# A change to a kernel

A Trainium2 kernel in raw Bass. Each change is traced through the code before it is run; then its result is given, and at the end why.

## The inputs

From the reference program:

~~~python
D_MODEL = 2048
BATCH = 1
SEQ = 512
DEPTH = 2
GRID_W = 64
HEAD_DIM = 128
A_HEADS = 8
A_KV_HEADS = 2
B_HEADS = 4
B_Q_LORA = 512
B_KV_LORA = 256
B_NOPE = 128
B_ROPE = 64
B_V = 128
C_HEADS = 4
WIN_ROWS = 8
WIN_COLS = 16
D_MIX = A_HEADS * HEAD_DIM + B_HEADS * B_V + C_HEADS * HEAD_DIM
Q_BLOCK = 128
ROPE_THETA = 10000.0
NORM_EPS = 1e-6
IN_SPLITS = (
    A_HEADS * HEAD_DIM,
    A_KV_HEADS * HEAD_DIM,
    A_KV_HEADS * HEAD_DIM,
    A_HEADS * HEAD_DIM,
    B_Q_LORA,
    B_KV_LORA,
    B_ROPE,
    B_HEADS * B_V,
    C_HEADS * HEAD_DIM,
    C_HEADS * HEAD_DIM,
    C_HEADS * HEAD_DIM,
    C_HEADS * HEAD_DIM,
)
D_IN = sum(IN_SPLITS)
D_MIX_2 = D_MODEL
EPS = 1e-6
SWA_HEAD_DIM = 64
SWA_HEADS = D_MIX_2 // 2 // SWA_HEAD_DIM
SWA_KV_HEADS = 4
SWA_GROUP = SWA_HEADS // SWA_KV_HEADS
SWA_WIDTH = SWA_HEADS * SWA_HEAD_DIM
SWA_KV_WIDTH = SWA_KV_HEADS * SWA_HEAD_DIM
WINDOW = 128
ROT_DIM = SWA_HEAD_DIM // 4
ROPE_THETA_2 = 500000.0
SG_GROUPS = 8
def setup_inputs(seed=0):
    out = dict(first_inputs(seed))
    for name, value in second_inputs(seed + 1).items():
        if name != "x":
            out[name + "_2"] = value
    return out
def setup_inputs(seed=0):
    import zlib
    import numpy as np
    out = dict(_drawn_inputs(seed))
    spreads = {}
    factors = {'b_mod_2': 4.894,
     'g_post_2': 4.7,
     'swa_sinks_2': 37.338,
     'sg_b_2': 4.845,
     'sg_ln_g_2': 8.0,
     'sg_ln_b_2': 47.18,
     'gla_b_gate_2': 6.691,
     'gla_norm_g_2': 5.774}
    for name, (base, spread) in spreads.items():
        noise = np.random.default_rng([zlib.crc32(name.encode()), seed]).standard_normal(out[name].shape)
        drawn = base * np.exp(spread * noise) if base else spread * noise
        out[name] = __import__('jax').numpy.asarray(drawn.astype(out[name].dtype))
    for name, factor in factors.items():
        out[name] = (out[name] * factor).astype(out[name].dtype)
    return out
~~~

## The kernel

This version passes the check below. Parts that the changes do not touch are left out, as marked.

~~~python
from contextlib import ExitStack
import numpy as np
import concourse.bass as bass
from concourse import mybir
F32 = mybir.dt.float32
F32R = mybir.dt.float32r
I32 = mybir.dt.int32
ALU = mybir.AluOpType
ACT = mybir.ActivationFunctionType
AX = mybir.AxisListType
P = 128
SEQ = 512
TT = SEQ // P
DM = 2048
KC = DM // P
PW = 512
ND = KC // 2
RS, RH = 2, 4
NOUT = DM // PW
NIN, NIN2 = 12, 11
NINS = NIN, NIN2
NP, NP2 = NIN + NOUT, NIN2 + NOUT
EPS = 1e-6
HD = 128
# ... lines 25 to 27 left out
DIN1 = 5952
# ... lines 29 to 35 stand in the diff
RPB_R, RPB_C = 15, 31
RPB_P = 2 * GRID_W - 1
GM = 14
MASKED = -1e30
S_H, S_KV, S_D, ROT = 16, 4, 64, 16
# ... lines 41 to 46 stand in the diff
GELU_A, GELU_B = 0.044715, 0.7978845608028654
class Count:
    def __init__(self, sem, per, credit=0):
        self.sem, self.per, self.credit = sem, per, credit
        self.made = 0
    def at(self, blk, l, n):
        return l * self.per[blk] + (self.credit + n + (2 * self.per[0] if blk else 0))
    def next(self):
        self.made += 1
        return self.sem
    def now(self, blk, l):
        return self.at(blk, l, self.made)
# ... lines 59 to 82 left out
    band = np.where((dist >= 0) & (dist < P), 0.0, -MASKED)
    band = band.astype(np.float32)
# ... lines 85 to 90 left out
        half = CHUNK >> (n + 1)
# ... lines 92 to 100 left out
def build(nc, io, only_first=False):
    with ExitStack() as ctx:
# ... lines 103 to 107 left out
        def sb(name, shape, dt=F32, at=None):
            size = int(np.prod(shape[1:])) * 4
            offset = place[0] if at is None else at
            t = nc.alloc_sbuf_tensor_at(name, shape, dt, offset=offset, align_bytes=4)
            if at is None:
                sb_at[name] = offset
                place[0] += size
                assert place[0] <= base + arena_bytes, (name, place[0] - base)
            return t
# ... lines 117 to 120 left out
        Y = sb("Y", [P, TT, DM])
# ... lines 122 to 130 left out
        ident = sb("ident", [P, P])
# ... lines 132 to 141 left out
        nmx = sb("nmx", [P, 4, 2])
        sm = sb("sm", [P, 4])
        ri = sb("ri", [P, 4, 2])
        wmod_at = sb_at["wmod"]
        band = sb("band", [P, 2 * P], at=wmod_at)
        sinks = sb("sinks", [P, S_H], at=wmod_at + 1024)
# ... lines 148 to 150 left out
        pos_f = sb("pos_f", [P, TT], at=wmod_at + 2128)
        freq = sb("freq", [P, ROT // 2], at=wmod_at + 2144)
        bias_c = sb("bias_c", [P, SG_G], at=wmod_at + 2176)
# ... lines 154 to 164 stand in the diff
            names = "abcd"[:len(shape)]
            v = of[:, first:first + size]
            if len(shape) == 1:
                return v
            return v.rearrange(f"p ({' '.join(names)}) -> p {' '.join(names)}",
                               **{n: s for n, s in zip(names, shape)})
        xs = view(0, TT, DM)
        probs = view(PP, 4, SEQ)
        probsT = view(PP + 2048, 4, SEQ)
        tanh_tmp = view(ZT, 2, PW)
        rpb_pad = view(ZV, RPB_P)
        bank = [ctx.enter_context(nc.psum_tensor(f"bank{i}", [P, 512], F32)) for i in range(8)]
        LIN, JOB, OUTB, SCORE, TURN = bank[0:4], bank[0:2], bank[2:4], bank[4:6], bank[6:8]
# ... lines 178 to 183 stand in the diff
        mod_dram = nc.dram_tensor("mod_rows", (2, 3 * DM), F32, kind="Internal").ap()
        x_dram = io["out"].rearrange("o (t p) d -> p (o t) d", p=P)
        x_in = io["x"].rearrange("o (t p) d -> p (o t) d", p=P)
        def sem(name):
            return ctx.enter_context(nc.semaphore(name))
        def count(name, per1, per2=None, credit=0):
            return Count(sem(name), (per1, per1 if per2 is None else per2), credit)
# ... lines 191 to 201 left out
        w_used = count("w_used", NP * (ND - 1), NP2 * (ND - 1), credit=RH - 1)
        lin_done = count("lin_done", NP * TT, NP2 * TT, credit=1)
        lin_free = [count(f"lin_free{t}", NP, NP2, credit=1) for t in range(TT)]
# ... lines 205 to 220 stand in the diff
        XS_READY, A_READY, BTM_READY, QPE_READY = 0, 8, 9, 10
# ... lines 222 to 261 left out
        dve_link = count("dve_link", DVE_LINKS1, DVE_LINKS2)
        aside = {}
        def apart(eng):
            if eng not in aside:
                aside[eng] = sem(f"aside{len(aside)}")
            eng.sem_inc(aside[eng], 1)
# ... lines 268 to 286 left out
        def tok(t):
            return slice(t * P, (t + 1) * P)
# ... lines 289 to 296 left out
        BR_A = dict(name="A", first=16, heads=A_H, scores=scores_a,
# ... lines 298 to 300 left out
        def turn_job(srcs, width, dst, scale=1.0):
            return ("turn", srcs, width, dst, scale)
        def mm_job(groups, n, dst, scale=1.0):
# ... lines 304 to 318 left out
        JOBS_B2 = [mm_job([(cqT[:, r, tok(t)], wuq_h[:, r, :, B_NOPE:]) for r in range(4)], B_H * B_ROPE,
# ... lines 320 to 324 left out
                  [mm_job([(ckvT[:, r, tok(t)], wukv_h[:, r, :, B_NOPE:]) for r in range(2)], SEQ, v_b[:, t, :])
                   for t in range(TT)]
        JOBS_B3 = [turn_job([qpe[:, t, h * B_ROPE:(h + 1) * B_ROPE] for t in range(TT)], B_ROPE, qpT[0:B_ROPE, h, :])
# ... lines 328 to 349 stand in the diff
        gelu_tmp = view(ZT, TT * PW)
        qk_g, vv_g = view(ZV, TT, 2, G_H * G_DK), view(ZK, TT, G_H * G_DV)
        gate_w, gate_b, gla_g = view(PP + 3136, 256), view(PP + 3392, 256), view(PP + 3648, G_DV)
# ... lines 353 to 371 left out
        JOBS_QC = [turn_job([qc_g[:, 2 * pr + i, tok(hp)] for i in range(2) for hp in range(2)], P,
                            qcT[:, 2 * pr:2 * pr + 2, :, :].rearrange("p t h n -> p (t h n)")) for pr in range(2)]
        @block.sync
        def _(sp):
# ... lines 376 to 463 left out
            with sp.Fori(0, 2) as l:
# ... lines 465 to 481 left out
                with sp.Fori(3, 7) as p:
                    for j in range(ND):
# ... lines 484 to 490 stand in the diff
                spread(ln_b, io["sg_ln_b_2"][one, :], sg_in)
# ... lines 492 to 516 left out
        def _(pe):
# ... lines 518 to 549 left out
            def job(blk, l, n, jb):
# ... lines 551 to 557 left out
                else:
                    for r, (lhs, rhs) in enumerate(parts):
                        mm = pe.matmul(JOB[n % 2][0:lhs.shape[-1], 0:width], lhs, rhs, start=(r == 0), stop=(r == len(parts) - 1))
                mm.then_inc(job_done.sem, 1)
            def score(blk, l, br, i):
                u = br["first"] + i
# ... lines 564 to 586 stand in the diff
                n = 4 * br["heads"]
# ... lines 588 to 596 left out
                pe.wait_ge(fin_done.sem, fin_done.at(blk, l, br["first"] + n))
# ... lines 598 to 616 left out
            with pe.Fori(0, 2) as l:
# ... lines 618 to 629 left out
                pe.wait_ge(job_ev.sem, job_ev.at(0, l, BR_C["j0"] + 8))
# ... lines 631 to 664 left out
                pe.wait_ge(job_ev.sem, job_ev.at(0, l, n))
                attention(0, l, BR_B)
                panel(0, l, NIN, src=Y, n0=KC)
# ... lines 668 to 673 stand in the diff
                    mm = pe.matmul(OUTB[n % 2][:, c:c + w], lhs, rhs, start=True, stop=True)
                mm.then_inc(ajob_done.sem, 1)
            def decay_sums(l, n, level, pr):
                ajob(l, n, [(gsum[:, level, :], la[:, 2 * pr + i, :], i * 256, 256) for i in range(2)])
            def level_turns(l, g, level, t):
# ... lines 679 to 683 left out
                for w in range(2):
                    for hp in range(2):
                        src = qk_g[:, t, w, tok(hp)] if level == LEVELS else qke[:, s % 2, t % 2, w, tok(hp)]
                        mm = pe.transpose(TURN[g % 2][:, tok(2 * w + hp)], src, ident[:, :])
                mm.then_inc(gt_done.sem, 1)
# ... lines 689 to 695 stand in the diff
                    for e in range(2):
                        half = slice(e * G_DK, (e + 1) * G_DK)
                        mm = pe.matmul(LEVEL[g % 2][e][:, tok(hp)], qkT[half, g % 2, 2 + hp, :], qkT[half, g % 2, hp, :],
# ... lines 699 to 705 stand in the diff
                pe.wait_ge(sg_in.sem, sg_in.at(1, l, 96))
                for pr in range(2):
                    pe.wait_ge(job_ev.sem, job_ev.at(1, l, n + 1 + pr + 1 - 2))
# ... lines 709 to 711 left out
                    mm.then_inc(job_done.sem, 1)
                pe.wait_ge(gla_in.sem, gla_in.at(1, l, 32))
                pe.wait_ge(prep.sem, prep.at(1, l, LA_READY + 1))
                for n_, (level, pr) in enumerate(((CUM, 0), (CUM, 1), (TAIL, 0), (TAIL, 1))):
                    decay_sums(l, n_, level, pr)
                ajob(l, 4, [(la[:, t, tok(hp)], gsum[:, CUM, CHUNK - 1:P:CHUNK], hp * 8 + 2 * t, 2)
# ... lines 718 to 728 stand in the diff
                            h = 2 * hp + e
                            mm = pe.matmul(JOB[c % 2][e * G_DK:(e + 1) * G_DK, tok(hp)],
                                           kt_g[half, t, h * G_DK:(h + 1) * G_DK], vv_g[half, t, tok(h)],
                                           start=True, stop=True)
                    mm.then_inc(job_done.sem, 1)
# ... lines 734 to 736 left out
                for g in range(len(order) + 1):
# ... lines 738 to 743 left out
                                decay_sums(l, 5 + k, k % LEVELS, k // LEVELS)
# ... lines 745 to 751 stand in the diff
                    apart(pe)
                    for h in range(G_H):
                        hp, e = h // 2, h % 2
# ... lines 755 to 762 left out
            with pe.Fori(0, 2) as l:
                pe.wait_ge(small_in.sem, small_in.at(1, l, 96))
                pe.wait_ge(lin_free[0].sem, lin_free[0].at(1, l, 0))
                job(1, l, 0, turn_job([rows[0:88, :]], P, None))
                pe.wait_ge(job_ev.sem, job_ev.at(1, l, 1))
                panel(1, l, 0, src=xs)
                apart(pe)
                with pe.Fori(1, 7) as p:
# ... lines 771 to 784 stand in the diff
                banks_free(l, NIN2, 1)
# ... lines 786 to 797 stand in the diff
                pe.wait_ge(prep.sem, prep.at(1, l, Y_READY + 1))
                panel(1, l, NIN2, src=Y, n0=KC)
# ... lines 800 to 803 left out
        def _(act):
# ... lines 805 to 826 left out
            def take_copy(dst, width=PW, blk=0):
                def go(l, p):
# ... lines 829 to 834 stand in the diff
                    for t in range(TT):
                        act.wait_ge(lin_done.sem, lin_done.at(blk, l, p * TT + t + 1))
                        if t >= 2:
                            act.wait_ge(lin_free[t - 2].sem, lin_free[t - 2].at(blk, l, p + 1))
                        act.activation(tanh_tmp[:, t % 2, :], LIN[t][:, :], ACT.Tanh, scale=0.5)\
                           .then_inc(tanh_done.sem, 1)
# ... lines 841 to 859 left out
                def go(k):
                    act.wait_ge(xp_done.sem, xp_done.at(blk, l, n0 + k + 1))
                    s = scale if isinstance(scale, float) else scale[:, k:k + 1]
                    act.activation(act_hi[:, k, :], XP[k % 4][:, :], ACT.Copy, scale=s).then_inc(xp_hi.sem, 1)
                return go
            def turned_mod(l):
                def go(k):
                    act.wait_ge(xp_done.sem, xp_done.at(1, l, k + 1))
                    act.wait_ge(xp_free.sem, xp_free.at(1, l, k + 1 - 2))
                    act.activation(turn_tmp[:, k % 2, :], XP[k % 4][:, :], ACT.Identity, scale=cols[:, k:k + 1],
                                   bias=cols[:, KC + k:KC + k + 1]).then_inc(xp_hi.sem, 1)
                return go
            def exp(blk, l, br, i):
                u = br["first"] + i
                act.wait_ge(max_done.sem, max_done.at(blk, l, u + 1))
                act.wait_ge(turn_done.sem, turn_done.at(blk, l, u + 1 - 4))
                kw = dict(bias=nmx[:, u % 4, 1:2])
                if br["name"] == "A":
# ... lines 878 to 894 stand in the diff
                for i in range(n + 2):
                    if i >= 2:
# ... lines 897 to 902 stand in the diff
                    act.wait_ge(sq_done.sem, sq_done.at(blk, l, TT + (p - NINS[blk]) * TT + t - 1))
                    act.wait_ge(lin_done.sem, lin_done.at(blk, l, p * TT + t + 1))
                    act.activation((mprod, macc)[t % 2][:, :], LIN[t][:, :], ACT.Square,
                                   accum_out=ss[:, bass.ds(TT + t * NOUT + p - NINS[blk], 1)]).then_inc(sq_done.sem, 1)
            act.sem_inc(exp_done.sem, exp_done.credit)
# ... lines 908 to 938 left out
            def sines(l):
                def go(j):
                    if j == 5:
                        act.wait_ge(angles_done.sem, angles_done.at(1, l, 1))
                        act.activation(rot[:, 1, :, :], rtmp[:, 2, :, :], ACT.Sin).then_inc(rot_done.sem, 1)
                        act.activation(rot[:, 0, :, :], rtmp[:, 3, :, :], ACT.Sin).then_inc(rot_done.sem, 1)
                return go
# ... lines 946 to 988 left out
            with act.Fori(0, 2) as l:
                square_sums(1, l)
# ... lines 991 to 1003 stand in the diff
                def cg_high(j):
                    if j == 3:
                        act.wait_ge(cg_in.sem, cg_in.at(1, l, 16))
                        act.activation(cgw_hi[:, :, :], cgw[:, :, :], ACT.Copy).then_inc(cg_hi.sem, 1)
# ... lines 1008 to 1017 left out
        def _(dve):
# ... lines 1019 to 1041 left out
            def take_copy(dst, width=PW, blk=0):
                def go(l, p):
# ... lines 1044 to 1049 stand in the diff
                    for t in range(TT):
                        dve.wait_ge(tanh_done.sem, tanh_done.at(blk, l, n(p) * TT + t + 1))
                        dve.scalar_tensor_tensor(out=Y[:, t, bass.ds(ycol(p), PW)], in0=tanh_tmp[:, t % 2, :], scalar=1.0,
                                                 in1=LIN[t][:, :], op0=ALU.add, op1=ALU.mult)\
                           .then_inc(lin_free[t].sem, 1)
# ... lines 1055 to 1081 left out
                def go(k):
                    dve.wait_ge(xp_hi.sem, xp_hi.at(blk, l, n0 + k + 1))
                    s = scale if isinstance(scale, float) else scale[:, k:k + 1]
                    dve.scalar_tensor_tensor(out=act_lo[:, k, :], in0=XP[k % 4][:, :], scalar=s,
                                             in1=act_hi[:, k, :].bitcast(F32), op0=ALU.mult, op1=ALU.subtract)\
                       .then_inc(xp_free.sem, 1)
                return go
            def turned_mod(l):
                def go(k):
                    dve.wait_ge(xp_hi.sem, xp_hi.at(1, l, k + 1))
                    dve.tensor_copy(act_hi[:, k, :], turn_tmp[:, k % 2, :]).then_inc(dve_link.next(), 1)
                    dve.wait_ge(dve_link.sem, dve_link.now(1, l))
                    dve.tensor_tensor(act_lo[:, k, :], turn_tmp[:, k % 2, :], act_hi[:, k, :].bitcast(F32), ALU.subtract)\
                       .then_inc(xp_free.sem, 1)
                return go
# ... lines 1097 to 1107 left out
            def row_max(blk, l, br, i):
# ... lines 1109 to 1112 left out
                if br["name"] == "C":
                    bias = g_c[:, h, 6 - 2 * t:14 - 2 * t, :].rearrange("p m k -> p (m k)")
                    apart(dve)
                    dve.tensor_tensor_reduce(s, s, bias, 1.0, 3.0e38, ALU.add, ALU.min, nm).then_inc(max_done.sem, 1)
                elif br["name"] == "A":
# ... lines 1118 to 1139 stand in the diff
                dve.scalar_tensor_tensor(out=y, in0=OUTB[u % 2][:, 0:dv], scalar=ri[:, u % 4, 0:1], in1=y,
                                         op0=ALU.mult, op1=ALU.mult).then_inc(fin_done.sem, 1)
            def attention(blk, l, br, early=None):
                n = 4 * br["heads"]
                for i in range(n + 3):
                    if early and i % 4 == 0 and i < n:
                        early(i // 4)
                    if i < n:
                        row_max(blk, l, br, i)
                    if i >= 3:
                        finish(blk, l, br, i - 3)
# ... lines 1151 to 1208 left out
                def go(j):
                    if j < 6:
                        a_sums(l, j - 2)
                    elif j == 6:
                        rsqrt(0, l, TT * (A_H + A_KV), HD)
                        dve.tensor_scalar(rsq[:, :, :], rs[:, 0:40].rearrange("p (t h) -> p t h", t=TT)[:, :, 0:A_H],
                                          SC_A, None, ALU.mult).then_inc(dve_link.next(), 1)
                    else:
                        a_rope(l, 0)
                return go
            def a_between2(l):
                def go(j):
                    if j < 5:
                        a_rope(l, j - 1)
# ... lines 1223 to 1299 left out
                dve.wait_ge(job_ev.sem, job_ev.at(0, l, BR_B["j0"] + 11))
# ... lines 1301 to 1323 left out
            def angles(l):
# ... lines 1325 to 1327 left out
                def go(j):
# ... lines 1329 to 1349 left out
                       .then_inc(dve_link.next(), 1)
# ... lines 1351 to 1356 stand in the diff
                dve.wait_ge(rot_done.sem, rot_done.at(1, l, 2))
# ... lines 1358 to 1392 left out
            def norm_between(l):
# ... lines 1394 to 1423 left out
                                done.then_inc(dve_link.next(), 1)
# ... lines 1425 to 1462 stand in the diff
                dve.wait_ge(soft_act.sem, soft_act.at(1, l, 2))
# ... lines 1464 to 1470 left out
                for n in range(2):
                    dve.wait_ge(ajob_ev.sem, ajob_ev.at(1, l, 2 + n + 1))
# ... lines 1473 to 1488 stand in the diff
                                                       scalar=decay[:, hp, c:c + 1], in1=JOB[c % 2][:, tok(hp)],
                                                       op0=ALU.mult, op1=ALU.add)
                        if hp == 0:
                            ins.then_inc(dve_link.next(), 1)
# ... lines 1493 to 1555 left out
            with dve.Fori(0, 2) as l:
# ... lines 1557 to 1561 left out
                dve.tensor_tensor(cols[:, 16:32], cols[:, 16:32], cols[:, 48:64], ALU.add).then_inc(dve_link.next(), 1)
                dve.tensor_scalar(bias_c[:, :], cols[:, 80:88], 0.5, None, ALU.mult).then_inc(dve_link.next(), 1)
                dve.wait_ge(dve_link.sem, dve_link.now(1, l))
                dve.scalar_tensor_tensor(out=cols[:, 0:16], in0=cols[:, 32:48], scalar=1.0, in1=cols[:, 0:16],
                                         op0=ALU.add, op1=ALU.mult).then_inc(dve_link.next(), 1)
# ... lines 1567 to 1589 stand in the diff
                panel(1, l, 10, take_copy(lambda t, p: vv_g[:, t, :], blk=1), between=norm_between(l))
                for t in range(TT):
                    dve.wait_ge(lin_free[t].sem, lin_free[t].at(1, l, NIN2))
# ... lines 1593 to 1671 left out
def kernel(**inputs):
# ... lines 1673 to 1677 left out
    band, freq, sums, masks = tables_2()
    arrays |= {"rope_a": rope_a, "rope_b": rope_b, "near_mask": near, "band": band, "freq": freq,
               "gla_sums": sums, "gla_masks": masks}
    io = {name: nc.dram_tensor(f"in_{name}", a.shape, mybir.dt.from_np(a.dtype), kind="ExternalInput").ap()
          for name, a in arrays.items()}
    io["out"] = nc.dram_tensor("out_0", (1, SEQ, DM), F32, kind="ExternalOutput").ap()
# ... lines 1684 to 1686 left out
~~~

## The check

Each version is built for the chip and then run in the instruction-level simulator with its race detector on. The run must end, and the outputs must be finite and agree with the reference within bounds. A version can fail by a data race, a semaphore race, a deadlock, NaN or inf, wrong values, a read of memory that it has not written, or a refusal by the build. The simulator fills memory that was never written with NaN and refuses most reads of bytes that still belong to an earlier tile.

## Change 1, to the kernel above

~~~diff
--- before.py
+++ after.py
@@ -29,7 +29,7 @@
 A_Q0, B_CQ0, B_CKV0, B_G0, C_Q0 = 0, 2560, 3072, 3392, 3904
 B_CKV_W = B_KV + B_ROPE
 LEAD = 2
-DVE_LINKS1, DVE_LINKS2 = 236, 334
+DVE_LINKS1, DVE_LINKS2 = 236, 302
 SC_A, SC_B, SC_C = HD ** -0.5, (B_NOPE + B_ROPE) ** -0.5, HD ** -0.5
 Y_B, Y_C = 1024, 1536
 UNITS = 64
@@ -41,6 +41,7 @@
 S_SC = S_D ** -0.5
 SG_G, SG_C = 8, 64
 G_H, G_DK, G_DV, G_RANK, CHUNK = 4, 64, 128, 16, 64
+PAIRS = S_H // 2 * TT
 LEVELS = 6
 CUM, TAIL = LEVELS, LEVELS + 1
 SU0, CG0, Z0 = 1536, 3584, 3600
@@ -154,11 +155,10 @@
         bnst = sb("bnst", [P, TT, 6], at=wmod_at + 2208)
         mv = sb("mv", [P, TT, 2], at=wmod_at + 2304)
         decay = sb("decay", [P, 2, 8], at=wmod_at + 2336)
-        es = sb("es", [P, 4], at=wmod_at + 2400)
+        sums_s = sb("sums_s", [P, 4, 2], at=wmod_at + 2400)
         cgw = sb("cgw", [P, KC, G_RANK], at=wmod_at + 2432)
         cgw_hi = sb("cgw_hi", [P, KC, G_RANK], F32R, at=sb_at["mprod"])
         cgw_lo = sb("cgw_lo", [P, KC, G_RANK], F32R, at=sb_at["mprod"] + 4 * KC * G_RANK)
-        den = sb("den", [P, 4], at=wmod_at + 2416)
         PP, ZQ, ZT, ZK, ZV = 0, 4096, 8192, 10240, 12288
         def view(first, *shape, of=zone):
             size = int(np.prod(shape))
@@ -178,6 +178,7 @@
         PAST = [bank[0:2], bank[6:8]]
         LEVEL = [bank[4:6], bank[0:2]]
         XP = bank[4:8]
+        PAIR_SCORE, PAIR_TURN, PAIR_OUT, PAIR_JOB = [bank[2:4], bank[4:6]], bank[6], [bank[7], bank[1]], bank[0]
         MSUM = bank[7]
         rpb_dram = nc.dram_tensor("rpb_pad", (2 * C_H * RPB_R, RPB_P), F32, kind="Internal").ap()
         g_dram = nc.dram_tensor("rpb_tiles", (2, P, C_H, GM, GRID_W), F32, kind="Internal").ap()
@@ -205,16 +206,16 @@
         xp_done = count("xp_done", 2 * KC)
         xp_hi = count("xp_hi", 2 * KC)
         xp_free = count("xp_free", 2 * KC, credit=4)
-        J1, J2 = 46, 39
+        J1, J2 = 46, 29
         job_done = count("job_done", J1, J2)
         job_ev = count("job_ev", J1, J2, credit=2)
-        score_done = count("score_done", UNITS)
-        max_done = count("max_done", UNITS)
-        exp_done = count("exp_done", UNITS, credit=2)
-        turn_done = count("turn_done", UNITS, credit=4)
-        pt_done = count("pt_done", UNITS, credit=2)
-        pv_done = count("pv_done", UNITS, credit=4)
-        fin_done = count("fin_done", UNITS, credit=2)
+        score_done = count("score_done", UNITS, PAIRS)
+        max_done = count("max_done", UNITS, 2 * PAIRS)
+        exp_done = count("exp_done", UNITS, PAIRS, credit=2)
+        turn_done = count("turn_done", UNITS, PAIRS, credit=4)
+        pt_done = count("pt_done", UNITS, PAIRS, credit=2)
+        pv_done = count("pv_done", UNITS, PAIRS, credit=4)
+        fin_done = count("fin_done", UNITS, PAIRS, credit=2)
         sq_done = count("sq_done", TT + TT * NOUT, TT + TT * NOUT)
         tanh_done = count("tanh_done", 16, 16)
         prep = count("prep", 15, 18, credit=TT)
@@ -328,22 +329,20 @@
                    for h in range(B_H)]
         assert 1 + len(JOBS_C + JOBS_AK + JOBS_AQ + JOBS_B1 + JOBS_B2 + JOBS_B3) == J1
         q_s, kv_s = view(ZQ, TT, S_H * S_D), view(ZV, TT, 2 * S_KV * S_D)
-        qT_s, kT_s = view(ZT, 4, SEQ), view(ZK, S_KV, SEQ)
+        def by_pairs(ap):
+            return ap.rearrange("p (r g d) -> p g r d", r=4, g=2)
         def keys_of(n):
             return [n] if n == 0 else [n - 1, n]
-        def scores_s(h, n):
-            ks = keys_of(n)
-            return [(qT_s[0:S_D, h % 4, tok(n)], kT_s[0:S_D, h // 4, ks[0] * P:(ks[-1] + 1) * P])]
-        BR_S = dict(name="S", first=0, heads=S_H, scores=scores_s, y=0, j0=1, blk=1,
-                    v=lambda h, kt: kv_s[:, kt, (S_KV + h // 4) * S_D:(S_KV + h // 4 + 1) * S_D])
-        def tiles_of(br, i):
-            return keys_of(i % 4) if br["name"] == "S" else list(range(TT))
-        def dv_of(br):
-            return S_D if br["name"] == "S" else HD
-        JOBS_SK = [turn_job([kv_s[:, t, g * S_D:(g + 1) * S_D] for t in range(TT)], S_D, kT_s[0:S_D, g, :])
-                   for g in range(S_KV)]
-        JOBS_SQ = [turn_job([q_s[:, t, h * S_D:(h + 1) * S_D] for t in range(TT)], S_D, qT_s[0:S_D, h % 4, :], -S_SC)
-                   for h in range(S_H)]
+        qT_p, kT_p = view(ZT, 4, SEQ), view(ZK, 2, SEQ)
+        probs_p, probsT_p = view(PP, 3, 2, 2 * P + 4), view(PP + 2048, 4, SEQ)
+        SINK = 2 * P
+        J_KT, J_QT = 1, 3
+        def pair_heads(hp):
+            return 8 * (hp // 4) + hp % 4, 8 * (hp // 4) + 4 + hp % 4
+        def turned_pair(n):
+            if n < J_QT:
+                return kv_s, n - J_KT, kT_p[:, n - J_KT, :]
+            return q_s, n - J_QT, qT_p[:, (n - J_QT) % 4, :]
         u_g, v_g = view(ZQ, TT, PW), view(ZQ + 2048, TT, PW)
         sg_wt, sg_wT = view(PP, SG_G, P), view(PP + 1024, SG_G, P)
         ln_g, ln_b = view(PP + 2048, PW), view(PP + 2560, PW)
@@ -484,7 +483,7 @@
                         double(1, l, p, j, io["w_in_2"], (p - 3) * PW + Z0)
                 for j in range(ND):
                     double(1, l, 7, j, io["w_in_2"], SU0)
-                sp.wait_ge(fin_done.sem, fin_done.at(1, l, UNITS))
+                sp.wait_ge(fin_done.sem, fin_done.at(1, l, PAIRS))
                 apart(sp)
                 sp.dma_start(sg_wt, io["sg_w_2"][one].rearrange("o g t s -> t (o g) s")).then_inc(sg_in.sem, 16)
                 spread(ln_g, io["sg_ln_g_2"][one, :], sg_in)
@@ -564,23 +563,23 @@
                 pe.wait_ge(exp_done.sem, exp_done.at(blk, l, u + 1 - 2))
                 parts = br["scores"](i // 4, i % 4)
                 for r, (lhs, rhs) in enumerate(parts):
-                    mm = pe.matmul(SCORE[u % 2][:, 0:P * len(tiles_of(br, i))], lhs, rhs, start=(r == 0),
+                    mm = pe.matmul(SCORE[u % 2][:, 0:P * len(range(TT))], lhs, rhs, start=(r == 0),
                                    stop=(r == len(parts) - 1))
                 mm.then_inc(score_done.sem, 1)
             def turn(blk, l, br, i):
                 u = br["first"] + i
                 pe.wait_ge(exp_done.sem, exp_done.at(blk, l, u + 1))
                 pe.wait_ge(pt_done.sem, pt_done.at(blk, l, u + 1 - 2))
-                for kt in range(len(tiles_of(br, i))):
+                for kt in range(len(range(TT))):
                     mm = pe.transpose(TURN[u % 2][:, tok(kt)], probs[:, u % 4, tok(kt)], ident[:, :])
                 mm.then_inc(turn_done.sem, 1)
             def pv(blk, l, br, i):
                 u = br["first"] + i
                 pe.wait_ge(pt_done.sem, pt_done.at(blk, l, u + 1))
                 pe.wait_ge(fin_done.sem, fin_done.at(blk, l, u + 1 - 2))
-                tiles = tiles_of(br, i)
+                tiles = range(TT)
                 for n, kt in enumerate(tiles):
-                    mm = pe.matmul(OUTB[u % 2][:, 0:dv_of(br)], probsT[:, u % 4, tok(n)], br["v"](i // 4, kt),
+                    mm = pe.matmul(OUTB[u % 2][:, 0:HD], probsT[:, u % 4, tok(n)], br["v"](i // 4, kt),
                                    start=(n == 0), stop=(n == len(tiles) - 1))
                 mm.then_inc(pv_done.sem, 1)
             def attention(blk, l, br, early=None):
@@ -668,6 +667,59 @@
                 apart(pe)
                 with pe.Fori(NIN + 1, NP) as p:
                     panel(0, l, p)
+            def pair_job(l, n):
+                x, c, _ = turned_pair(n)
+                pe.wait_ge(job_ev.sem, job_ev.at(1, l, n))
+                apart(pe)
+                for t in range(TT):
+                    mm = pe.transpose(PAIR_JOB[:, tok(t)], x[:, t, tok(c)], ident[:, :])
+                mm.then_inc(job_done.sem, 1)
+            def pair_score(l, i):
+                hp, n = i // 4, i % 4
+                ks = keys_of(n)
+                w = P * len(ks)
+                pe.wait_ge(exp_done.sem, exp_done.at(1, l, i + 1 - 2))
+                for e in range(2):
+                    half = slice(e * S_D, (e + 1) * S_D)
+                    mm = pe.matmul(PAIR_SCORE[i % 2][e][:, SINK - w:SINK], qT_p[half, hp % 4, tok(n)],
+                                   kT_p[half, hp // 4, ks[0] * P:(ks[-1] + 1) * P], start=True, stop=True)
+                mm.then_inc(score_done.sem, 1)
+            def pair_turn(l, i):
+                nk = len(keys_of(i % 4))
+                pe.wait_ge(exp_done.sem, exp_done.at(1, l, i + 1))
+                pe.wait_ge(pt_done.sem, pt_done.at(1, l, i))
+                for e in range(2):
+                    for x in range(nk):
+                        c = SINK - (nk - x) * P
+                        mm = pe.transpose(PAIR_TURN[:, tok(e * nk + x)], probs_p[:, i % 3, e, c:c + P], ident[:, :])
+                mm.then_inc(turn_done.sem, 1)
+            def pair_pv(l, i):
+                ks = keys_of(i % 4)
+                pe.wait_ge(pt_done.sem, pt_done.at(1, l, i + 1))
+                pe.wait_ge(fin_done.sem, fin_done.at(1, l, i + 1 - 2))
+                for e, h in enumerate(pair_heads(i // 4)):
+                    v = (S_KV + h // 4) * S_D
+                    c = e * S_D
+                    for x, kt in enumerate(ks):
+                        mm = pe.matmul(PAIR_OUT[i % 2][:, c:c + S_D], probsT_p[:, i % 4, tok(e * len(ks) + x)], kv_s[:, kt, v:v + S_D],
+                                       start=(x == 0), stop=(x == len(ks) - 1))
+                mm.then_inc(pv_done.sem, 1)
+            def swa(l):
+                for n in range(J_KT, J_QT + 1):
+                    pair_job(l, n)
+                for i in range(PAIRS + 3):
+                    if i % 4 == 0 and i < PAIRS:
+                        hp = i // 4
+                        if hp + 1 < S_H // 2:
+                            pair_job(l, J_QT + hp + 1)
+                        pe.wait_ge(job_ev.sem, job_ev.at(1, l, J_QT + hp + 1))
+                    if i < PAIRS:
+                        pair_score(l, i)
+                    if 2 <= i < PAIRS + 2:
+                        pair_turn(l, i - 2)
+                    if i >= 3:
+                        pair_pv(l, i - 3)
+                pe.wait_ge(fin_done.sem, fin_done.at(1, l, PAIRS))
             def ajob(l, n, parts):
                 pe.wait_ge(ajob_ev.sem, ajob_ev.at(1, l, n + 1 - 2))
                 for lhs, rhs, c, w in parts:
@@ -689,7 +741,7 @@
             def level_scores(l, g):
                 pe.wait_ge(gte_done.sem, gte_done.at(1, l, g + 1))
                 if g == 1:
-                    pe.wait_ge(job_ev.sem, job_ev.at(1, l, 39))
+                    pe.wait_ge(job_ev.sem, job_ev.at(1, l, 29))
                 if g >= 2:
                     pe.wait_ge(gm_done.sem, gm_done.at(1, l, g + 1 - 2))
                 for hp in range(2):
@@ -699,7 +751,7 @@
                                        start=True, stop=True)
                 mm.then_inc(gs_done.sem, 1)
             def gla(l):
-                n = 27
+                n = 17
                 pe.wait_ge(cg_lo.sem, cg_lo.at(1, l, 1))
                 job(1, l, n, JOB_CG)
                 pe.wait_ge(job_ev.sem, job_ev.at(1, l, n + 1))
@@ -718,11 +770,11 @@
                             for hp in range(2) for t in range(TT)])
                 for pr in range(2):
                     pe.wait_ge(prep.sem, prep.at(1, l, QC_READY + pr + 1))
-                    job(1, l, 30 + pr, JOBS_QC[pr])
+                    job(1, l, 20 + pr, JOBS_QC[pr])
                 pe.wait_ge(ge_done.sem, ge_done.at(1, l, 2))
                 for c in range(7):
                     t, half = c // 2, slice(c % 2 * CHUNK, (c % 2 + 1) * CHUNK)
-                    pe.wait_ge(job_ev.sem, job_ev.at(1, l, 32 + c + 1 - 2))
+                    pe.wait_ge(job_ev.sem, job_ev.at(1, l, 22 + c + 1 - 2))
                     apart(pe)
                     for hp in range(2):
                         for e in range(2):
@@ -745,7 +797,7 @@
                     if g >= 1:
                         level_scores(l, g - 1)
                 pe.wait_ge(ga_done.sem, ga_done.at(1, l, 24))
-                pe.wait_ge(job_ev.sem, job_ev.at(1, l, 39))
+                pe.wait_ge(job_ev.sem, job_ev.at(1, l, 29))
                 for t in range(TT):
                     if t >= 2:
                         pe.wait_ge(go_free.sem, go_free.at(1, l, t + 1 - 2))
@@ -771,14 +823,7 @@
                     panel(1, l, p)
                 banks_free(l, 7, 1)
                 pe.wait_ge(prep.sem, prep.at(1, l, S_READY + 1))
-                j0 = BR_S["j0"]
-                for n, jb in enumerate(JOBS_SK + JOBS_SQ[0:1]):
-                    job(1, l, j0 + n, jb)
-                def next_queries2(h):
-                    if h + 1 < S_H:
-                        job(1, l, j0 + 5 + h, JOBS_SQ[h + 1])
-                    pe.wait_ge(job_ev.sem, job_ev.at(1, l, j0 + 5 + h))
-                attention(1, l, BR_S, next_queries2)
+                swa(l)
                 apart(pe)
                 with pe.Fori(7, 11) as p:
                     panel(1, l, p)
@@ -786,12 +831,12 @@
                 pe.wait_ge(gla_in.sem, gla_in.at(1, l, 32))
                 pe.wait_ge(prep.sem, prep.at(1, l, SG_READY + 1))
                 for n in range(2):
-                    job(1, l, 21 + n, turn_job([sg_wt[:, 4 * n + i, :] for i in range(4)], P, None))
+                    job(1, l, 11 + n, turn_job([sg_wt[:, 4 * n + i, :] for i in range(4)], P, None))
                 for n in range(4):
-                    pe.wait_ge(job_ev.sem, job_ev.at(1, l, max(23, 23 + n + 1 - 2)))
+                    pe.wait_ge(job_ev.sem, job_ev.at(1, l, max(13, 13 + n + 1 - 2)))
                     for i in range(2):
                         g = 2 * n + i
-                        mm = pe.matmul(JOB[(23 + n) % 2][:, i * 256:(i + 1) * 256], sg_wT[:, g, :],
+                        mm = pe.matmul(JOB[(13 + n) % 2][:, i * 256:(i + 1) * 256], sg_wT[:, g, :],
                                        v_g[:, :, g * SG_C:(g + 1) * SG_C], start=True, stop=True)
                     mm.then_inc(job_done.sem, 1)
                 gla(l)
@@ -829,6 +874,14 @@
                     for t in (0, 2):
                         act.wait_ge(lin_done.sem, lin_done.at(blk, l, p * TT + t + 1))
                         act.activation(dst(t, p), LIN[t][:, 0:width], ACT.Copy).then_inc(lin_free[t].sem, 1)
+                return go
+            def take_queries(panel_of):
+                def go(l, p):
+                    for t in (0, 2):
+                        act.wait_ge(lin_done.sem, lin_done.at(1, l, p * TT + t + 1))
+                        act.activation(by_pairs(q_s[:, t, panel_of * PW:(panel_of + 1) * PW]),
+                                       LIN[t][:, :].rearrange("p (g r d) -> p g r d", g=2, r=4), ACT.Copy)\
+                           .then_inc(lin_free[t].sem, 1)
                 return go
             def take_tanh(blk=0):
                 def go(l, p):
@@ -878,17 +931,14 @@
                     kw["scale"] = rsq[:, i % 4, i // 4:i // 4 + 1]
                 elif br["name"] != "B":
                     kw["scale"] = -1.0
-                w = P * len(tiles_of(br, i))
+                w = P * len(range(TT))
                 act.activation(probs[:, u % 4, 0:w], SCORE[u % 2][:, 0:w], ACT.Exp, accum_out=sm[:, u % 4:u % 4 + 1], **kw)\
                    .then_inc(exp_done.sem, 1)
-                if br["name"] == "S":
-                    act.activation(es[:, u % 4:u % 4 + 1], sinks[:, i // 4:i // 4 + 1], ACT.Exp, bias=nmx[:, u % 4, 1:2],
-                                   scale=-1.0)
             def take_turn(blk, l, br, i):
                 u = br["first"] + i
                 act.wait_ge(turn_done.sem, turn_done.at(blk, l, u + 1))
                 act.wait_ge(pv_done.sem, pv_done.at(blk, l, u + 1 - 4))
-                w = P * len(tiles_of(br, i))
+                w = P * len(range(TT))
                 act.activation(probsT[:, u % 4, 0:w], TURN[u % 2][:, 0:w], ACT.Copy).then_inc(pt_done.sem, 1)
             def attention(blk, l, br):
                 n = 4 * br["heads"]
@@ -897,6 +947,26 @@
                         take_turn(blk, l, br, i - 2)
                     if i < n:
                         exp(blk, l, br, i)
+            def pair_exp(l, i):
+                w = P * len(keys_of(i % 4))
+                act.wait_ge(turn_done.sem, turn_done.at(1, l, i + 1 - 3))
+                for e in range(2):
+                    act.wait_ge(max_done.sem, max_done.at(1, l, 2 * i + e + 1))
+                    ins = act.activation(probs_p[:, i % 3, e, SINK - w:SINK + 1], PAIR_SCORE[i % 2][e][:, SINK - w:SINK + 1],
+                                         ACT.Exp, bias=nmx[:, i % 4, e:e + 1], scale=-1.0,
+                                         accum_out=sums_s[:, i % 4, e:e + 1])
+                ins.then_inc(exp_done.sem, 1)
+            def pair_turned(l, i):
+                w = 2 * P * len(keys_of(i % 4))
+                act.wait_ge(turn_done.sem, turn_done.at(1, l, i + 1))
+                act.wait_ge(pv_done.sem, pv_done.at(1, l, i + 1 - 4))
+                act.activation(probsT_p[:, i % 4, 0:w], PAIR_TURN[:, 0:w], ACT.Copy).then_inc(pt_done.sem, 1)
+            def swa(l):
+                for i in range(PAIRS + 2):
+                    if i >= 2:
+                        pair_turned(l, i - 2)
+                    if i < PAIRS:
+                        pair_exp(l, i)
             def out_panel(blk, l, p, after, turned=None):
                 panel(blk, l, p, None, after=after, turned=turned)
                 for t in range(TT):
@@ -991,13 +1061,13 @@
                 for j in range(LEAD):
                     split_hi(1, l, 0, j)
                 act.wait_ge(prep.sem, prep.at(1, l, XS_READY + 1))
-                panel(1, l, 0, take_copy(lambda t, p: q_s[:, t, 0:PW], blk=1), turned=turned_mod(l))
-                panel(1, l, 1, take_copy(lambda t, p: q_s[:, t, PW:2 * PW], blk=1), between=sines(l))
+                panel(1, l, 0, take_queries(0), turned=turned_mod(l))
+                panel(1, l, 1, take_queries(1), between=sines(l))
                 panel(1, l, 2, take_copy(lambda t, p: kv_s[:, t, :], blk=1))
                 with act.Fori(3, 7) as p:
                     panel(1, l, p, take_tanh(1))
                 act.wait_ge(sink_in.sem, sink_in.at(1, l, 16))
-                attention(1, l, BR_S)
+                swa(l)
                 with act.Fori(7, 9) as p:
                     panel(1, l, p, take_copy(lambda t, p: zone[:, bass.ds(ZQ + (p - 7) * 2048 + t * PW, PW)], blk=1))
                 panel(1, l, 9, take_copy(lambda t, p: view(ZV, TT, PW)[:, t, :], blk=1), between=gelu_between(l))
@@ -1044,6 +1114,13 @@
                     for t in (1, 3):
                         dve.wait_ge(lin_done.sem, lin_done.at(blk, l, p * TT + t + 1))
                         dve.tensor_copy(dst(t, p), LIN[t][:, 0:width]).then_inc(lin_free[t].sem, 1)
+                return go
+            def take_queries(panel_of):
+                def go(l, p):
+                    for t in (1, 3):
+                        dve.wait_ge(lin_done.sem, lin_done.at(1, l, p * TT + t + 1))
+                        dve.tensor_copy(by_pairs(q_s[:, t, panel_of * PW:(panel_of + 1) * PW]),
+                                        LIN[t][:, :].rearrange("p (g r d) -> p g r d", g=2, r=4)).then_inc(lin_free[t].sem, 1)
                 return go
             def take_gate(ycol, n, blk=0):
                 def go(l, p):
@@ -1118,22 +1195,13 @@
                     dve.tensor_reduce(m, s, AX.X, ALU.max, negate=True).then_inc(dve_link.next(), 1)
                     dve.wait_ge(dve_link.sem, dve_link.now(blk, l))
                     dve.tensor_tensor(nm, m, rsq[:, t, h:h + 1], ALU.mult).then_inc(max_done.sem, 1)
-                elif br["name"] == "S":
-                    w = P * len(tiles_of(br, i))
-                    apart(dve)
-                    dve.tensor_tensor_reduce(s[:, 0:w], s[:, 0:w], band[:, 2 * P - w:2 * P], 1.0, sinks[:, h:h + 1],
-                                             ALU.add, ALU.min, nm).then_inc(max_done.sem, 1)
                 else:
                     dve.tensor_reduce(nm, s, AX.X, ALU.max, negate=True).then_inc(max_done.sem, 1)
             def finish(blk, l, br, i):
                 u = br["first"] + i
                 h, t = i // 4, i % 4
                 dve.wait_ge(pv_done.sem, pv_done.at(blk, l, u + 1))
-                total, dv = sm[:, u % 4:u % 4 + 1], dv_of(br)
-                if br["name"] == "S":
-                    total = den[:, u % 4:u % 4 + 1]
-                    dve.tensor_tensor(total, sm[:, u % 4:u % 4 + 1], es[:, u % 4:u % 4 + 1], ALU.add).then_inc(dve_link.next(), 1)
-                    dve.wait_ge(dve_link.sem, dve_link.now(blk, l))
+                total, dv = sm[:, u % 4:u % 4 + 1], HD
                 dve.reciprocal(ri[:, u % 4, 0:1], total).then_inc(dve_link.next(), 1)
                 dve.wait_ge(dve_link.sem, dve_link.now(blk, l))
                 y = Y[:, t, br["y"] + h * dv:br["y"] + (h + 1) * dv]
@@ -1351,6 +1419,48 @@
                     dve.wait_ge(dve_link.sem, dve_link.now(1, l))
                     dve.tensor_scalar(cosine, prod, -1.0, np.pi / 2, ALU.mult, ALU.add).then_inc(angles_done.sem, 1)
                 return go
+            def pair_job(l, n):
+                _, _, dst = turned_pair(n)
+                dve.wait_ge(job_done.sem, job_done.at(1, l, n + 1))
+                if n < J_QT:
+                    dve.tensor_copy(dst, PAIR_JOB[:, :]).then_inc(job_ev.sem, 1)
+                else:
+                    dve.tensor_scalar(dst, PAIR_JOB[:, :], -S_SC, None, ALU.mult).then_inc(job_ev.sem, 1)
+            def pair_max(l, i):
+                n, w = i % 4, P * len(keys_of(i % 4))
+                dve.wait_ge(score_done.sem, score_done.at(1, l, i + 1))
+                for e, h in enumerate(pair_heads(i // 4)):
+                    s = PAIR_SCORE[i % 2][e]
+                    if n < 2:
+                        dve.tensor_copy(s[:, SINK:SINK + 1], sinks[:, h:h + 1]).then_inc(dve_link.next(), 1)
+                    apart(dve)
+                    dve.tensor_tensor_reduce(s[:, SINK - w:SINK], s[:, SINK - w:SINK], band[:, SINK - w:SINK], 1.0,
+                                             sinks[:, h:h + 1], ALU.add, ALU.min, nmx[:, i % 4, e:e + 1])\
+                       .then_inc(max_done.sem, 1)
+            def pair_finish(l, i):
+                n = i % 4
+                dve.wait_ge(pv_done.sem, pv_done.at(1, l, i + 1))
+                dve.reciprocal(ri[:, i % 4, :], sums_s[:, i % 4, :]).then_inc(dve_link.next(), 1)
+                dve.wait_ge(dve_link.sem, dve_link.now(1, l))
+                for e, h in enumerate(pair_heads(i // 4)):
+                    y = Y[:, n, h * S_D:(h + 1) * S_D]
+                    c = e * S_D
+                    ins = dve.scalar_tensor_tensor(out=y, in0=PAIR_OUT[i % 2][:, c:c + S_D], scalar=ri[:, i % 4, e:e + 1], in1=y,
+                                                   op0=ALU.mult, op1=ALU.mult)
+                    if e == 0:
+                        ins.then_inc(dve_link.next(), 1)
+                    else:
+                        ins.then_inc(fin_done.sem, 1)
+            def swa(l):
+                for n in range(J_KT, J_QT + 1):
+                    pair_job(l, n)
+                for i in range(PAIRS + 3):
+                    if i % 4 == 0 and i // 4 + 1 < S_H // 2:
+                        pair_job(l, J_QT + i // 4 + 1)
+                    if i < PAIRS:
+                        pair_max(l, i)
+                    if i >= 3:
+                        pair_finish(l, i - 3)
             def swa_rope(l):
                 for t in range(TT):
                     dve.wait_ge(lin_free[t].sem, lin_free[t].at(1, l, 3))
@@ -1425,38 +1535,38 @@
                 return go
             def spatial(l):
                 for n in range(2):
-                    dve.wait_ge(job_done.sem, job_done.at(1, l, 21 + n + 1))
+                    dve.wait_ge(job_done.sem, job_done.at(1, l, 11 + n + 1))
                     dve.scalar_tensor_tensor(out=sg_wT[:, 4 * n:4 * n + 4, :],
-                                             in0=JOB[(21 + n) % 2][:, :].rearrange("p (g t) -> p g t", g=4), scalar=0.5,
+                                             in0=JOB[(11 + n) % 2][:, :].rearrange("p (g t) -> p g t", g=4), scalar=0.5,
                                              in1=gmasks[:, LEVELS + 1, :].unsqueeze(1).broadcast_to([P, 4, P]),
                                              op0=ALU.mult, op1=ALU.mult).then_inc(job_ev.sem, 1)
                 for n in range(4):
-                    dve.wait_ge(job_done.sem, job_done.at(1, l, 23 + n + 1))
+                    dve.wait_ge(job_done.sem, job_done.at(1, l, 13 + n + 1))
                     for i in range(2):
                         g = 2 * n + i
                         tmp = view(PP + (n % 2) * PW + i * 256, TT, SG_C)
-                        src = JOB[(23 + n) % 2][:, i * 256:(i + 1) * 256].rearrange("p (t c) -> p t c", t=TT)
+                        src = JOB[(13 + n) % 2][:, i * 256:(i + 1) * 256].rearrange("p (t c) -> p t c", t=TT)
                         ins = dve.scalar_tensor_tensor(out=tmp, in0=src, scalar=bias_c[:, g:g + 1],
                                                        in1=u_g[:, :, g * SG_C:(g + 1) * SG_C], op0=ALU.add, op1=ALU.mult)
                         if i == 1:
                             ins.then_inc(job_ev.sem, 1)
                         else:
                             ins.then_inc(dve_link.next(), 1)
-                    dve.wait_ge(job_ev.sem, job_ev.at(1, l, 23 + n + 1))
+                    dve.wait_ge(job_ev.sem, job_ev.at(1, l, 13 + n + 1))
                     dve.wait_ge(dve_link.sem, dve_link.now(1, l))
                     for i in range(2):
                         g = 2 * n + i
                         y = Y[:, :, Y_B + g * SG_C:Y_B + (g + 1) * SG_C]
                         dve.tensor_tensor(y, y, view(PP + (n % 2) * PW + i * 256, TT, SG_C), ALU.mult).then_inc(dve_link.next(), 1)
             def gla(l):
-                dve.wait_ge(job_done.sem, job_done.at(1, l, 28))
+                dve.wait_ge(job_done.sem, job_done.at(1, l, 18))
                 dve.tensor_copy(cgT[0:G_RANK, :], JOB[1][0:G_RANK, :]).then_inc(job_ev.sem, 1)
                 for pr in range(2):
-                    dve.wait_ge(job_done.sem, job_done.at(1, l, 28 + pr + 1))
+                    dve.wait_ge(job_done.sem, job_done.at(1, l, 18 + pr + 1))
                     dve.tensor_tensor(lg[:, pr * 512:(pr + 1) * 512].rearrange("p (t n) -> p t n", t=2),
                                       JOB[pr % 2][:, :].rearrange("p (t n) -> p t n", t=2),
                                       over(gate_b, 2), ALU.add).then_inc(job_ev.sem, 1)
-                dve.wait_ge(job_ev.sem, job_ev.at(1, l, 30))
+                dve.wait_ge(job_ev.sem, job_ev.at(1, l, 20))
                 dve.scalar_tensor_tensor(out=soft, in0=lg, scalar=-1.0, in1=lg, op0=ALU.mult, op1=ALU.min)\
                    .then_inc(soft_dve.sem, 1)
                 dve.tensor_scalar(qk_g[:, :, 0, :], qk_g[:, :, 0, :], G_DK ** -0.5, None, ALU.mult).then_inc(dve_link.next(), 1)
@@ -1473,16 +1583,16 @@
                     dve.tensor_tensor(kt_g[:, 2 * n:2 * n + 2, :], qk_g[:, 2 * n:2 * n + 2, 1, :], eg[:, n % 2, :, :],
                                       ALU.mult).then_inc(ge_done.sem, 1)
                 for pr in range(2):
-                    take_job(1, l, 30 + pr, JOBS_QC[pr])
+                    take_job(1, l, 20 + pr, JOBS_QC[pr])
                 dve.wait_ge(ajob_ev.sem, ajob_ev.at(1, l, 5))
                 dve.memset(state[:, 0, :, :], 0.0).then_inc(dve_link.next(), 1)
                 for c in range(7):
-                    dve.wait_ge(job_done.sem, job_done.at(1, l, 32 + c + 1))
+                    dve.wait_ge(job_done.sem, job_done.at(1, l, 22 + c + 1))
                     if c == 0:
                         dve.tensor_copy(state[:, 1, :, :], JOB[0][:, 0:256].rearrange("p (h v) -> p h v", h=2))\
                            .then_inc(job_ev.sem, 1)
                         continue
-                    dve.wait_ge(job_ev.sem, job_ev.at(1, l, 32 + c))
+                    dve.wait_ge(job_ev.sem, job_ev.at(1, l, 22 + c))
                     dve.wait_ge(dve_link.sem, dve_link.now(1, l))
                     for hp in range(2):
                         ins = dve.scalar_tensor_tensor(out=state[:, c + 1, hp, :], in0=state[:, c, hp, :],
@@ -1567,23 +1677,17 @@
                 normalise(1, l)
                 for j in range(LEAD):
                     split_lo(1, l, 0, j)
-                panel(1, l, 0, take_copy(lambda t, p: q_s[:, t, 0:PW], blk=1), turned=turned_mod(l))
-                panel(1, l, 1, take_copy(lambda t, p: q_s[:, t, PW:2 * PW], blk=1), between=angles(l))
+                panel(1, l, 0, take_queries(0), turned=turned_mod(l))
+                panel(1, l, 1, take_queries(1), between=angles(l))
                 panel(1, l, 2, take_copy(lambda t, p: kv_s[:, t, :], blk=1))
                 dve.wait_ge(x_saved.sem, x_saved.at(1, l, 16 * TT))
                 panel(1, l, 3, take_gate(lambda p: 0, lambda p: 0, 1), between=lambda j: swa_rope(l) if j == 4 else None)
                 with dve.Fori(4, 7) as p:
                     panel(1, l, p, take_gate(lambda p: (p - 3) * PW, lambda p: p - 3, 1))
-                j0 = BR_S["j0"]
                 dve.wait_ge(sink_in.sem, sink_in.at(1, l, 16))
                 dve.tensor_scalar(sinks[:, :], sinks[:, :], -1.0, None, ALU.mult).then_inc(dve_link.next(), 1)
                 dve.wait_ge(dve_link.sem, dve_link.now(1, l))
-                for n, jb in enumerate(JOBS_SK + JOBS_SQ[0:1]):
-                    take_job(1, l, j0 + n, jb)
-                def next_queries2(h):
-                    if h + 1 < S_H:
-                        take_job(1, l, j0 + 5 + h, JOBS_SQ[h + 1])
-                attention(1, l, BR_S, next_queries2)
+                swa(l)
                 with dve.Fori(7, 9) as p:
                     panel(1, l, p, take_copy(lambda t, p: zone[:, bass.ds(ZQ + (p - 7) * 2048 + t * PW, PW)], blk=1))
                 panel(1, l, 9, take_copy(lambda t, p: view(ZV, TT, PW)[:, t, :], blk=1), between=gelu_between(l))
~~~

### Trace

1. Hunks in order.
 - DVE_LINKS2 334→302; PAIRS = 16//2*4 = 32.
 - `es` and `den` go; `sums_s` takes wmod_at+2400.
 - PAIR_SCORE banks 2,3/4,5; PAIR_TURN 6; PAIR_OUT 7,1; PAIR_JOB 0.
 - J2 39→29; attention counters get PAIRS for block 1, max_done 2*PAIRS.
 - New views qT_p, kT_p, probs_p, probsT_p; `pair_heads`, `turned_pair`.
 - SP waits fin_done for PAIRS.
 - PE, ACT and DVE each get `swa`; the "S" branches go.
 - Panels 0 and 1 store q_s through `by_pairs`.
 - Later job numbers drop by 10.

2. Bytes. `sums_s` is 4*2*4 = 32 bytes, 2400..2432, and `cgw` starts at 2432. probs_p is 3*2*260 = 1560 elements from PP, below probsT_p at PP+2048. kT_p is 1024 elements from ZK, half the old kT_s. qT_p covers the old qT_s range. No new overlap.

3. Job numbers. Job 0, then keys 1 and 2, queries 3..10, spatial 11,12 and 13..16, cg 17, gate 18,19, QC 20,21, chunks 22..28: 29 jobs, equal to J2. The shift of 10 is even, so JOB[n % 2] parities hold: 17 uses JOB[1], which `JOB[1][0:G_RANK, :]` reads, and 22+c agrees with JOB[c % 2].

4. dve_link. The old swa spent 2 per finish over 64 units, 128. The new one spends 2 copies in each of 16 steps with n < 2, 32, plus 2 per pair_finish over 32, 64: total 96. 334-128+96 = 302. The constant agrees.

5. Counter totals per l: score, exp, turn, pt, pv and fin each rise 32; max rises once per e, 64. All equal their per[1]. Block 0 keeps UNITS, so the base 2*per[0] stands.

6. Head mapping. `by_pairs` stores source head g*4+r at r*128+g*64. Pair hp of panel 0 therefore holds heads hp and hp+4; panel 1 gives 8+r and 12+r, as `pair_heads` says. kT_p[:, hp//4] holds kv heads 2*(hp//4)+e in half e. For hp=5, heads 9 and 13 need kv heads 2 and 3: kT_p index 1, halves 0 and 1; V uses h//4 = 2 and 3. Right. Does rope break under the permutation? Its body is left out; a per-head rotation identical for all heads would not notice. Nothing printed makes it head-dependent.

7. Arithmetic. Queries carry -S_SC, and sinks are negated before `swa`. The reduce gives min(-score+band, -sink), which is -max. Exp with scale -1 gives exp(score-max), and column 256 gives exp(sink-max). The accumulator over w+1 columns is the full denominator. Band masks with +1e30, so masked entries go to 0. For n=0, w=128, columns 128..255 meet band 128..255. Right.

8. Is column 256 always written before ACT reads it? Copies run only at `if n < 2`. i=0 fills banks 2,3 and i=1 fills 4,5; i=2,3 reuse them with the same heads. Scores write SINK-w..SINK-1 only. `start=True` clears bits, not data, as the Trainium skill says in PSUM — Partial Sum Buffer, and the column is only read, never accumulated. At i=4 the new copy follows score_done for 4, which followed exp 2. At i=29 the same holds for hp 7. No stale or unwritten read.

9. Is the sink copy complete when exp starts? ACT waits max_done 2i+e+1, posted by the reduce issued after the copy on VectorE. The Trainium skill's PSUM page calls the ScalarE/VectorE queues strict FIFO, and its VectorE page says the next op does not start until the pipe empties, but warns that this is no visibility fence for a same-engine read after write. The reader here is another engine, started on the later reduce's completion semaphore. The reduce itself does not read column 256. The order rests on in-order completion of two VectorE writes.

10. Bank sharing in scores. e=0 uses partitions 0..63 and e=1 64..127, hence different row tiles. They land in separate banks, 2 and 3 or 4 and 5. While ACT reads bank 2, VectorE works on bank 3: separate. Score i waits exp_done for i-1 completions, so exp i-2 has released the set. No collision.

11. PAIR_TURN has one bank. Turn i waits `pt_done.at(1, l, i)`, so copy i-1 has ended; nk=2 fills 512 columns, nk=1 fills 256. PAIR_OUT[i%2]: pv i waits fin for i-1 completions, hence finish i-2. Its e groups close one after the other, so the second start harms no open sum. PAIR_JOB: job n waits job_ev for n evacuations, so one bank is enough.

12. SBUF slots. probs_p[i%3]: exp i waits turn for i-2 completions, so turn i-3 has read it. probsT_p[i%4]: copy i waits pv i-4. sums_s and nmx: exp i+4 waits max i+4, behind finish i in VectorE order; max i+4 waits score i+4, behind exp i+2. qT_p: at i=4hp job hp+1 overwrites pair hp-3, whose scores VectorE has already awaited.

13. Deadlock. PE step i: score i (exp i-2), turn i-2 (exp i-2, copy i-3), pv i-3 (copy i-3, finish i-5). ACT step i: copy i-2, then exp i (max i, turn i-3). DVE step i: max i (score i), finish i-3 (pv i-3). Every edge goes backward. At i=4 PE issues job 5 after evacuation 4; DVE awaits job 5 before max 4. At i=28 no job follows and PE waits job_ev 11, all of 0..10. Tails: PE and DVE reach 34, ACT 33, all closing unit 31.

14. Hand-over. PE waits fin_done for 32 before panel 7 reuses banks 0..3; finish 31 implies exp 31, copy 31 and all readers. SP waits the same before loading PP. banks_free(l, 7, 1) and S_READY still precede swa on PE; ACT's probs writes follow max_done, hence earlier VectorE work. Waiting on sink_in in ACT is harmless.

15. Legality. The copy into PSUM is fp32. The q_s evacuation matches `p g r d` on both sides, within four dims. Half operands start at partitions 0 and 64, both legal tile rows.

16. Weighing: no fault found. The riskiest access is ACT's read of PSUM column 256, closed by the n < 2 copies ahead of each max_done increment. Left-out lines (rope, the link reset) keep some doubt. The forecast is a pass.

Verdict before the run: it passes the check (chance of passing: 86 in 100).

### Result

The version passed the check. It also gave the right result on a Trainium2 chip.

## Why change 1 passed

A near version failed with a data race:

~~~text
PsumBankConflict: PSUM bank conflict (core 0): DVE READ(bank1) and the earlier PE WRITE(bank1) both use PSUM bank 1, partitions 0-31, and nothing orders them: the earlier instruction is PE instruction #9394 and engine DVE is only synchronized with PE instructions through #9380.
Prior Instruction I-7146 :  PE Matmult out=[dt.float32@bank1_set+192:[[512, 128], [1, 64]]] in=[dt.float32@zone_56_set+13120:[[14336, 128], [1, 64]], dt.float32@zone_56_set+2944:[[14336, 128], [1, 128]]] start_tensor_calc=False stop_tensor_calc=True tile_size=(128, 128) tile_position=(0, 0)  update:S[pv_done]++1
[cut]
~~~

From that version to this one (the hunks that bear on the fault; one other is left out):

~~~diff
--- before.py
+++ after.py
@@ -179,5 +179,5 @@
         LEVEL = [bank[4:6], bank[0:2]]
         XP = bank[4:8]
-        PAIR_SCORE, PAIR_TURN, PAIR_OUT, PAIR_JOB = [bank[2:4], bank[4:6]], bank[6:8], bank[1], bank[0]
+        PAIR_SCORE, PAIR_TURN, PAIR_OUT, PAIR_JOB = [bank[2:4], bank[4:6]], bank[6], [bank[7], bank[1]], bank[0]
         MSUM = bank[7]
         rpb_dram = nc.dram_tensor("rpb_pad", (2 * C_H * RPB_R, RPB_P), F32, kind="Internal").ap()
@@ -688,19 +688,19 @@
                 nk = len(keys_of(i % 4))
                 pe.wait_ge(exp_done.sem, exp_done.at(1, l, i + 1))
-                pe.wait_ge(pt_done.sem, pt_done.at(1, l, i + 1 - 2))
+                pe.wait_ge(pt_done.sem, pt_done.at(1, l, i))
                 for e in range(2):
                     for x in range(nk):
                         c = SINK - (nk - x) * P
-                        mm = pe.transpose(PAIR_TURN[i % 2][:, tok(e * nk + x)], probs_p[:, i % 3, e, c:c + P], ident[:, :])
+                        mm = pe.transpose(PAIR_TURN[:, tok(e * nk + x)], probs_p[:, i % 3, e, c:c + P], ident[:, :])
                 mm.then_inc(turn_done.sem, 1)
             def pair_pv(l, i):
                 ks = keys_of(i % 4)
                 pe.wait_ge(pt_done.sem, pt_done.at(1, l, i + 1))
-                pe.wait_ge(fin_done.sem, fin_done.at(1, l, i + 1 - 4))
+                pe.wait_ge(fin_done.sem, fin_done.at(1, l, i + 1 - 2))
                 for e, h in enumerate(pair_heads(i // 4)):
                     v = (S_KV + h // 4) * S_D
-                    c = i % 4 * P + e * S_D
+                    c = e * S_D
                     for x, kt in enumerate(ks):
-                        mm = pe.matmul(PAIR_OUT[:, c:c + S_D], probsT_p[:, i % 4, tok(e * len(ks) + x)], kv_s[:, kt, v:v + S_D],
+                        mm = pe.matmul(PAIR_OUT[i % 2][:, c:c + S_D], probsT_p[:, i % 4, tok(e * len(ks) + x)], kv_s[:, kt, v:v + S_D],
                                        start=(x == 0), stop=(x == len(ks) - 1))
                 mm.then_inc(pv_done.sem, 1)
@@ -1445,6 +1445,6 @@
                 for e, h in enumerate(pair_heads(i // 4)):
                     y = Y[:, n, h * S_D:(h + 1) * S_D]
-                    c = i % 4 * P + e * S_D
-                    ins = dve.scalar_tensor_tensor(out=y, in0=PAIR_OUT[:, c:c + S_D], scalar=ri[:, i % 4, e:e + 1], in1=y,
+                    c = e * S_D
+                    ins = dve.scalar_tensor_tensor(out=y, in0=PAIR_OUT[i % 2][:, c:c + S_D], scalar=ri[:, i % 4, e:e + 1], in1=y,
                                                    op0=ALU.mult, op1=ALU.mult)
                     if e == 0:
~~~

The easiest place to break is the output bank. `pair_pv` on PE writes the bank that `pair_finish` on DVE reads, and PE runs ahead of DVE. Here `PAIR_OUT` is `[bank[7], bank[1]]`, indexed `i % 2`, and PE waits `fin_done.at(1, l, i + 1 - 2)`. That means i-1 finishes, units 0 to i-2, so the last reader of the same bank is done. Finish i-1 may still run, but in the other bank.

The near version kept all outputs in `bank[1]`, in four column slots `c = i % 4 * P + e * S_D`, and waited only `i + 1 - 4`, units 0 to i-4. The message's PE write at +192 fits i % 4 = 1, e = 1 (128 + 64); it incremented `pv_done`. The DVE read is the `PAIR_OUT` input (`in0`) of an earlier unit's `pair_finish`, the only DVE access to bank 1 inside `swa`: DVE was synchronized only through PE #9380 while the write is #9394. Disjoint columns did not help: the message names the bank and partitions 0-31, and the Trainium skill (PSUM — Partial Sum Buffer) says a different address in the same bank and quadrant still collides. That rule decides the case.

The second output bank was taken from the turned probabilities. `PAIR_TURN` became one bank, and `pt_done.at(1, l, i)` makes turn i follow copies 0 to i-1.

The trace in hindsight. The forecast was right. Step 11 decided it: it gave the two output banks, the wait for finish i-2, and the single turn bank behind copy i-1. Recounted: 334-128+96 = 302, 29 jobs, 32 pairs, 64 maxima, job 5 at i=4, and last indices 34 and 33.

Step 16 ranked column 256 as riskiest, while the near run shows that the output bank was the tight place. Step 6 rested on the left-out rope body and step 16 on a left-out link reset; the pass settles both for the simulator, and the chip's right result covers this version's output. Step 9's ordering of sink copy and reduce also came through the race check.

To carry over. When attention outputs are packed into one PSUM bank with a deeper slot count, check the writer's wait against the last reader of the bank, in the quadrants used, and not of the column slot.
